# A change to a kernel

A Trainium2 kernel in Tile. Each change is traced through the code before it is run; then its result is given, and at the end why.

## The inputs

From the reference program:

~~~python
D_MODEL = 2048
BATCH = 1
SEQ = 256
DEPTH = 2
CHUNK = 64
N_META = 16
N_MIXERS = 2
N_MLA = (DEPTH + N_MIXERS - 1) // N_MIXERS
N_LRU = DEPTH // N_MIXERS
MLA_HEADS = 16
Q_LORA = 512
KV_LORA = 512
QK_NOPE = 128
QK_ROPE = 64
V_HEAD = 128
ROPE_THETA = 10000.0
Q_BLOCK = 128
D_RNN = D_MODEL
RNN_BLOCKS = 16
RNN_BW = D_RNN // RNN_BLOCKS
CONV_W = 4
LRU_C = 8.0
D_FF = -(-8 * D_MODEL // (3 * 256)) * 256
RMS_EPS = 1e-6
NEG_BIG = -1e30
kernel_name = 'hybrid_mla_rglru_streaming_trunk'
~~~

The reference program's inputs, by name, type and shape:

~~~text
x: float32 [1, 256, 2048]
meta_tokens: float32 [16, 2048]
norm_mix: float32 [2, 2048]
norm_ffn: float32 [2, 2048]
norm_final: float32 [2048]
mla_w_in: float32 [1, 2048, 1088]
mla_q_norm: float32 [1, 512]
mla_kv_norm: float32 [1, 512]
mla_w_uq: float32 [1, 512, 3072]
mla_w_ukv: float32 [1, 512, 4096]
mla_w_o: float32 [1, 2048, 2048]
lru_w_in: float32 [1, 2048, 4096]
lru_conv_w: float32 [1, 4, 2048]
lru_conv_b: float32 [1, 2048]
lru_w_gate_a: float32 [1, 16, 128, 128]
lru_b_gate_a: float32 [1, 16, 128]
lru_w_gate_x: float32 [1, 16, 128, 128]
lru_b_gate_x: float32 [1, 16, 128]
lru_lambda: float32 [1, 2048]
lru_w_o: float32 [1, 2048, 2048]
ffn_w_gu: float32 [2, 2048, 11264]
ffn_w_down: float32 [2, 5632, 2048]
~~~

## The kernel

This version passes the check below.

~~~python
from contextlib import ExitStack
import numpy as np
import concourse.bass as bass
import concourse.tile as tile
from concourse import mybir
from concourse._compat import with_exitstack
F32 = mybir.dt.float32
F32R = mybir.dt.float32r
AF = mybir.ActivationFunctionType
ALU = mybir.AluOpType
P = 128
D = 2048
KD = D // P
SEQ = 256
META = 16
T = SEQ + META
CHUNK = 64
HEADS = 16
LORA = 512
KL = LORA // P
NOPE = 128
ROPE = 64
VH = 128
DFF = 5632
NF = DFF // P
CONV_W = 4
EPS = 1e-6
NEG = -1e30
SCALE = (NOPE + ROPE) ** -0.5
LRU_C = 8.0
FGROUPS = [(0, 16), (16, 32), (32, 44)]
LRU_GROUP = 4
QA, QB, QC = 0, META, META + 2 * CHUNK
VEC = {}
_n = 0
for _name, _w in [("gm0", KD), ("gf0", KD), ("gm1", KD), ("gf1", KD), ("gfin", KD),
                  ("qn", KL), ("kvn", KL), ("cw", CONV_W * KD), ("cb", KD),
                  ("ba", KD), ("bx", KD), ("lam", KD)]:
    VEC[_name] = _n
    _n += _w
NVEC = _n
CST = {}
_n = 0
for _name, _w in [("id", P), ("km", 2)]:
    CST[_name] = (_n, _n + _w)
    _n += _w
NCST = _n
RAW_BUFS = 6
W_BUFS = 6
@with_exitstack
def trunk(ctx: ExitStack, tc: tile.TileContext, a: dict):
    nc = tc.nc
    ctx.enter_context(tc.manual_schedule())
    cpool = ctx.enter_context(tc.tile_pool(name="cpool", bufs=1))
    xpool = ctx.enter_context(tc.tile_pool(name="xpool", bufs=1))
    wpool = ctx.enter_context(tc.tile_pool(name="wpool", bufs=3))
    tmp = ctx.enter_context(tc.tile_pool(name="tmp", bufs=2))
    ps_acc = ctx.enter_context(tc.tile_pool(name="ps_acc", bufs=4, space=bass.MemoryType.PSUM))
    vec = cpool.tile([P, NVEC], F32, name="vec")
    cst = cpool.tile([P, NCST], F32, name="cst")
    ones = cpool.tile([P, P], F32, name="ones")
    nc.gpsimd.memset(ones, 1.0)
    def v(name, i=0, n=1):
        c = VEC[name] + i
        return vec[:, c:c + n]
    def c(name):
        lo, hi = CST[name]
        return cst[:, lo:hi]
    ident = c("id")
    specs = []
    def add(ap, idx, cuts=None):
        base = len(specs)
        for i in idx:
            n = ap.shape[2]
            cc = cuts or (0, n // 2, n)
            for lo, hi in zip(cc, cc[1:]):
                specs.append((ap[i][:, lo:hi], hi - lo))
        return base
    b_win = add(a["w_in"], range(2 * KL + 1))
    b_att = len(specs)
    for j in range(HEADS // 2):
        add(a["w_att"], [j], [P * KL * x for x in (0, 2, 4, 5, 7)])
    b_wo = add(a["w_o"], range(KD))
    def add_ffn(l):
        gb, db = [], []
        for g, (f0, f1) in enumerate(FGROUPS):
            gb.append(add(a["w_gu"], range((l * NF + f0) * 2, (l * NF + f1) * 2)))
            db.append(add(a[f"w_dn{g}"], range(l * KD, (l + 1) * KD)))
        return gb, db
    ffn0 = add_ffn(0)
    b_xb, b_yb = {}, {}
    for n0 in range(0, KD, LRU_GROUP):
        for e, d in enumerate((b_xb, b_yb)):
            for n in range(n0, n0 + LRU_GROUP):
                d[n] = add(a["w_lin"], [2 * n + e])
    b_lo = add(a["w_lo"], range(KD))
    ffn1 = add_ffn(1)
    RAW, W, GATE = {}, {}, {}
    def tt(name, tag=None, bufs=None, n=T, dt=F32, pool=None):
        return (pool or tmp).tile([P, n], dt, tag=tag or name, name=name, bufs=bufs)
    def split(src, xh, xl):
        nc.scalar.copy(xh, src)
        nc.vector.tensor_tensor(xl, src, xh.bitcast(F32), op=ALU.subtract)
    def split_x(src, g, x, lo=0):
        xh, xl = x[0], x[1]
        nc.scalar.activation(xh[:, lo:], src[:, lo:], AF.Copy, scale=g)
        nc.vector.scalar_tensor_tensor(xl[:, lo:], src[:, lo:], g, xh[:, lo:].bitcast(F32),
                                       op0=ALU.mult, op1=ALU.subtract)
    def load(i):
        if i < len(specs):
            ap, n = specs[i]
            RAW[i] = wpool.tile([P, n], F32, tag="raw", name=f"raw{i}", bufs=RAW_BUFS)
            nc.sync.dma_start(out=RAW[i], in_=ap)
    def split_hi(i):
        if i < len(specs):
            W[i] = [wpool.tile([P, specs[i][1]], F32R, tag="wh", name=f"wh{i}", bufs=W_BUFS), None]
            nc.scalar.copy(W[i][0], RAW[i])
    def split_lo(i):
        if i < len(specs):
            wl = W[i][1] = wpool.tile([P, specs[i][1]], F32R, tag="wl", name=f"wl{i}", bufs=W_BUFS)
            nc.vector.tensor_tensor(wl, RAW.pop(i), W[i][0].bitcast(F32), op=ALU.subtract)
    def done(i):
        W.pop(i)
        split_hi(i + W_BUFS)
        split_lo(i + W_BUFS - 1)
        load(i + W_BUFS - 1 + RAW_BUFS)
    def mm3(ps, w, off, xs, ks, first, last, t0=0, both=False):
        wh, wl = w
        for j, k in enumerate(ks):
            x = xs[k]
            lo = (off + j) * P
            if both:
                nc.tensor.matmul(ps, lhsT=wh[:, lo:lo + P], rhs=x.both[:, :, t0:T], start=(k == first), stop=False)
                nc.tensor.matmul(ps[:, :T - t0], lhsT=wl[:, lo:lo + P], rhs=x[0][:, t0:T], start=False,
                                 stop=(k == last))
                continue
            xh, xl = x[0][:, t0:T], x[1][:, t0:T]
            nc.tensor.matmul(ps, lhsT=wh[:, lo:lo + P], rhs=xh, start=(k == first), stop=False)
            nc.tensor.matmul(ps, lhsT=wh[:, lo:lo + P], rhs=xl, start=False, stop=False)
            nc.tensor.matmul(ps, lhsT=wl[:, lo:lo + P], rhs=xh, start=False, stop=(k == last))
    def product(ps, i, xs, nk, t0=0, both=False, between=None):
        out = ps if both else ps[:, :T - t0]
        mm3(out, W[i], 0, xs, range(nk // 2), 0, nk - 1, t0, both)
        done(i)
        if between is not None:
            between()
        mm3(out, W[i + 1], 0, xs, range(nk // 2, nk), 0, nk - 1, t0, both)
    def acc_tile(name):
        return ps_acc.tile([P, 512], F32, tag="acc", name=name)
    class SumSq:
        def __init__(self, name, lo=0):
            self.name, self.lo = name, lo
            self.parts = {}
            self.n = 0
        def add(self, src, e=0):
            lo = self.lo
            square = nc.scalar.square
            if e == 2:
                square = lambda o, i: nc.gpsimd.tensor_tensor(o, i, i, op=ALU.mult)
            if e not in self.parts:
                acc = tt(f"ss{e}_{self.name}", tag="ssacc", bufs=2)
                self.parts[e] = acc[:, lo:]
                square(self.parts[e], src[:, lo:])
            else:
                sq = tt("sq", bufs=2)
                square(sq[:, lo:], src[:, lo:])
                eng = nc.vector if e == 1 else nc.gpsimd
                eng.tensor_tensor(self.parts[e], self.parts[e], sq[:, lo:], op=ALU.add)
            self.n += 1
        def newton(self, var, y, q):
            nc.vector.reciprocal(q, var)
            nc.scalar.activation(y, q, AF.Sqrt)
            nc.vector.tensor_tensor(q, y, y, op=ALU.mult)
            nc.vector.tensor_tensor(q, q, var, op=ALU.mult)
            nc.vector.tensor_scalar(q, q, -0.5, 1.5, op0=ALU.mult, op1=ALU.add)
        def variance(self, out, ps):
            nc.vector.tensor_scalar(out, ps, 1.0 / (self.n * P), EPS, op0=ALU.mult, op1=ALU.add)
        def rstd(self, out, pool, tag):
            lo = self.lo
            ps = pool.tile([P, 512], F32, tag=tag, name=f"ssps_{self.name}")
            accs = list(self.parts.values())
            for i, acc in enumerate(accs):
                nc.tensor.matmul(ps[:, lo:T], lhsT=ones, rhs=acc, start=(i == 0), stop=(i == len(accs) - 1))
            var, y, q = (tt(t, bufs=1)[:, lo:] for t in ("var", "rsy", "rsq"))
            self.variance(var, ps[:, lo:T])
            self.newton(var, y, q)
            nc.vector.tensor_tensor(out[:, lo:], y, q, op=ALU.mult)
        def rstd_soon(self, out, pool, tag):
            lo = self.lo
            NQ = -(-(T - lo) // P)
            NQ += (T - lo) % NQ != 0
            n = (T - lo) // NQ
            ps = pool.tile([P, 512], F32, tag=tag, name=f"ssps_{self.name}")
            accs = list(self.parts.values())
            for j in range(NQ):
                for i, acc in enumerate(accs):
                    nc.tensor.matmul(ps[:n, T + j:T + j + 1], lhsT=acc[:, j * n:(j + 1) * n], rhs=ones[:, 0:1],
                                     start=(i == 0), stop=(i == len(accs) - 1))
            var, y, q = (tt(t, n=4, bufs=1)[:n, :NQ] for t in ("vars", "rsys", "rsqs"))
            self.variance(var, ps[:n, T:T + NQ])
            self.newton(var, y, q)
            nc.vector.tensor_tensor(y, y, q, op=ALU.mult)
            diag = tt("diag", bufs=1)[:n, :NQ * n].rearrange("p (j t) -> p j t", j=NQ)
            nc.vector.tensor_tensor(diag, ident[:n, None, :n].broadcast_to([n, NQ, n]),
                                    y[:, :, None].broadcast_to([n, NQ, n]), op=ALU.mult)
            def end():
                nc.tensor.matmul(ps[:, lo:T], lhsT=ones[:n], rhs=diag, start=True, stop=True)
                nc.scalar.copy(out[:, lo:], ps[:, lo:T])
                return ps[:, lo:T]
            return end
    class Pair:
        def __init__(self, pool, name, tag=None, bufs=None):
            self.both = pool.tile([P, 2, T], F32R, name=name, tag=tag or name, bufs=bufs)
        def __getitem__(self, i):
            return self.both[:, i, :]
    def total(ps):
        low = tt("low", n=SEQ, bufs=2)
        nc.scalar.copy(low, ps[:, SEQ:2 * SEQ])
        return low, ps[:, :SEQ]
    hall = xpool.tile([P, KD, T], F32, name="hall")
    h = [hall[:, k, :] for k in range(KD)]
    X = [Pair(xpool, f"x{k}") for k in range(KD)]
    Y = [Pair(xpool, f"y{k}") for k in range(2 * KL)]
    rstd = xpool.tile([P, T], F32, name="rstd")
    half = KD // 2
    M0 = 3
    for i in range(2 * M0):
        RAW[i] = wpool.tile([P, half * P], F32, tag="raw", name=f"raw{i}", bufs=RAW_BUFS)
        W[i] = [wpool.tile([P, half * P], F32R, tag=t, name=f"{t}{i}", bufs=W_BUFS) for t in ("wh", "wl")]
    nc.sync.dma_start(out=vec, in_=a["vec"])
    parts = [(0, 1), (1, 3), (3, 5), (5, 8), (8, 12), (12, 16)]
    for k0, k1 in parts:
        i, b = divmod(k0, half)
        sl = slice(b * P, (b + k1 - k0) * P)
        nc.sync.dma_start(out=hall[:, k0:k1, :], in_=a["hT"][:, k0:k1, :])
        for j in range(i, 2 * M0, 2):
            nc.sync.dma_start(out=RAW[j][:, sl], in_=specs[j][0][:, sl])
    for i in range(2 * M0, RAW_BUFS):
        load(i)
    nc.sync.dma_start(out=cst, in_=a["cst"])
    warm = acc_tile("warm")
    for i in range(8):
        nc.tensor.matmul(warm[:, :P], lhsT=ones, rhs=ones, start=True, stop=True)
    ss = SumSq("n0")
    LATE = (3, 6, 9, 11, 13, 15)
    first = [acc_tile(f"win{m}") for m in range(M0)]
    for k0, k1 in parts:
        i, b = divmod(k0, half)
        sl = slice(b * P, (b + k1 - k0) * P)
        split(RAW[i][:, sl], W[i][0][:, sl], W[i][1][:, sl])
        for k in range(k0, k1):
            split_x(h[k], v("gm0", k), X[k])
            if k not in LATE:
                ss.add(h[k], 2)
        for j in range(i + 2, 2 * M0, 2):
            split(RAW[j][:, sl], W[j][0][:, sl], W[j][1][:, sl])
        for m in range(M0):
            mm3(first[m][:, :T], W[i + 2 * m], b, X, range(k0, k1), 0, KD - 1)
    for i in range(W_BUFS):
        RAW.pop(i)
        load(i + RAW_BUFS)
    def refill(i):
        W.pop(i)
        split_hi(i + W_BUFS)
        if i:
            split_lo(i + W_BUFS - 1)
            load(i + W_BUFS - 1 + RAW_BUFS)
    refill(0)
    refill(1)
    for k in LATE:
        ss.add(h[k], 1)
    nc.vector.tensor_tensor(ss.parts[2], ss.parts[2], ss.parts.pop(1), op=ALU.add)
    refill(2)
    att = ctx.enter_context(ExitStack())
    apool = att.enter_context(tc.tile_pool(name="apool", bufs=1))
    ps_s = att.enter_context(tc.tile_pool(name="ps_s", bufs=2, space=bass.MemoryType.PSUM))
    CQ, CK = Y[:KL], Y[KL:]
    cst2 = apool.tile([P, 2, T], F32, name="cst2")
    nc.sync.dma_start(out=cst2, in_=a["rope"])
    rstd_q = apool.tile([P, T], F32, name="rstd_q")
    rstd_k = apool.tile([P, T], F32, name="rstd_k")
    cosq = apool.tile([P, T], F32, name="cosq")
    sinq = apool.tile([P, T], F32, name="sinq")
    kr = [apool.tile([P, T], F32, name=f"kr{i}") for i in range(2)]
    NST = 3
    mxs = [apool.tile([P, 3], F32, name=f"mxs{i}") for i in range(NST)]
    sms = [apool.tile([P, 3], F32, name=f"sms{i}") for i in range(NST)]
    for t in mxs + sms:
        nc.gpsimd.memset(t, 1.0)
    def rope(ps, cs, sn, out):
        sw = tt("sw", bufs=2, pool=apool)
        nc.scalar.copy(sw[0:64], ps[64:128, :T])
        nc.scalar.copy(sw[64:128], ps[0:64, :T])
        nc.vector.tensor_tensor(out, ps[:, :T], cs, op=ALU.mult)
        nc.gpsimd.tensor_tensor(sw, sw, sn, op=ALU.mult)
        nc.gpsimd.tensor_tensor(out, out, sw, op=ALU.add)
    krs = []
    ssc = {"q": SumSq("cq"), "k": SumSq("ck")}
    def win_out(m, ps):
        cc = tt(f"cc{m}", tag="cc", bufs=4, pool=apool)
        nc.vector.tensor_tensor(cc, ps[:, :T], rstd, op=ALU.mult)
        return cc
    def win_split(m, cc):
        which = "q" if m < KL else "k"
        split_x(cc, v("qn" if which == "q" else "kvn", m % KL), Y[m])
        ssc[which].add(cc)
    def win_rope(ps):
        cosk, sink = tt("cosk", bufs=1, pool=apool), tt("sink", bufs=1, pool=apool)
        nc.gpsimd.tensor_tensor(cosk, cst2[:, 0, :], rstd, op=ALU.mult)
        nc.gpsimd.tensor_tensor(sink, cst2[:, 1, :], rstd, op=ALU.mult)
        krf = tt("krf", bufs=1, pool=apool)
        rope(ps, cosk, sink, krf)
        krs.append(krf)
    first.append(acc_tile(f"win{M0}"))
    b = b_win + 2 * M0
    mm3(first[M0][:, :T], W[b], 0, X, range(half), 0, KD - 1)
    end = ss.rstd_soon(rstd, ps_s, "s")
    refill(3)
    mm3(first[M0][:, :T], W[b + 1], 0, X, range(half, KD - 2), 0, KD - 1)
    end()
    mm3(first[M0][:, :T], W[b + 1], half - 2, X, range(KD - 2, KD), 0, KD - 1)
    ccs = [win_out(m, ps) for m, ps in enumerate(first)]
    for m, cc in enumerate(ccs):
        win_split(m, cc)
        if m < 2:
            refill(4 + m)
    done(b)
    done(b + 1)
    for m in range(M0 + 1, 2 * KL + 1):
        ps = acc_tile(f"win{m}")
        b = b_win + 2 * m
        product(ps, b, X, KD)
        if m == 2 * KL:
            end = ssc["k"].rstd_soon(rstd_k, ps_s, "s")
            win_rope(ps)
        else:
            win_split(m, win_out(m, ps))
        done(b + 1)
        if m == KL + 1:
            ssc["q"].rstd(rstd_q, ps_s, "s")
            nc.gpsimd.tensor_tensor(cosq, cst2[:, 0, :], rstd_q, op=ALU.mult)
            nc.gpsimd.tensor_tensor(sinq, cst2[:, 1, :], rstd_q, op=ALU.mult)
    qT, qrT, kT, vT, probs = {}, {}, {}, {}, {}
    def project(hd, w, off, xs, rs, tag, bufs):
        ps = acc_tile(f"{tag}{hd}")
        mm3(ps[:, :T], w, off, xs, range(KL), 0, KL - 1)
        if tag == "qr":
            out = tt(f"qr{hd}", tag=tag, bufs=bufs, pool=apool)
            rope(ps, cosq, sinq, out)
            return out
        out = tt(f"{tag}{hd}", tag=tag, bufs=bufs, pool=apool)
        nc.vector.tensor_tensor(out, ps[:, :T], rs, op=ALU.mult)
        return out
    TILES = [(QA, QB), (QB, QC), (QC, T)]
    def scores(hd):
        j, e = divmod(hd, 2)
        ps = ps_s.tile([P, 512], F32, tag="s", name=f"s{hd}")
        out = []
        off = 0
        for q0, q1 in TILES[::-1]:
            rows, nk = q1 - q0, q1
            sc = ps[:rows, off:off + nk]
            off += nk
            nc.tensor.matmul(sc, lhsT=qT[hd][:, q0:q1], rhs=kT[hd][:, :nk], start=True, stop=False)
            nc.tensor.matmul(sc, lhsT=qrT[j][:, q0:q1], rhs=kr[e][:, :nk], start=False, stop=True)
            out.append(sc)
        return out[::-1]
    def softmax_in(hd, sc):
        mx, sm = mxs[hd % NST], sms[hd % NST]
        pr = []
        for i in (2, 1, 0):
            rows, nk = sc[i].shape
            if i:
                blk = sc[i][:CHUNK, nk - CHUNK:nk]
                nc.vector.tensor_scalar(blk, blk, NEG, None, op0=ALU.add)
            nc.vector.reduce_max(mx[:rows, i:i + 1], sc[i], axis=mybir.AxisListType.X)
        nc.vector.tensor_scalar(mx, mx, -SCALE, None, op0=ALU.mult)
        for i in (2, 1, 0):
            rows, nk = sc[i].shape
            p = apool.tile([P, nk], F32, tag=f"p{i}", name=f"p{i}_{hd}", bufs=2)
            nc.scalar.activation(p[:rows], sc[i], AF.Exp, bias=mx[:rows, i:i + 1], scale=SCALE,
                                 accum_out=sm[:rows, i:i + 1])
            pr.append(p)
        probs[hd] = pr[::-1]
    def softmax_out(hd):
        sm = sms[hd % NST]
        nc.vector.reciprocal(sm, sm)
        for i, (q0, q1) in enumerate(TILES):
            rows = q1 - q0
            p = probs[hd][i]
            nc.vector.tensor_scalar(p[:rows], p[:rows], sm[:rows, i:i + 1], None, op0=ALU.mult)
    def transposes(hd):
        pa, pb, pc = probs.pop(hd)
        vv = vT.pop(hd)
        t1 = ps_s.tile([P, 512], F32, tag="t1", name=f"t1_{hd}", bufs=1)
        t2 = ps_s.tile([P, 512], F32, tag="t2", name=f"t2_{hd}", bufs=1)
        def tr(out, in_):
            n = in_.shape[0]
            nc.tensor.transpose(out, in_, ident[:n, :n])
        tr(t1[:, 0:128], vv[:, QB:QC])
        tr(t2[:, 0:128], vv[:, QC:T])
        tr(t2[:META, 128:256], vv[:, QA:QB])
        tr(t1[:, 128:256], pb[:, QB:QC])
        tr(t1[:, 256:384], pc[:, QB:QC])
        tr(t1[:, 384:512], pc[:, QC:T])
        tr(t2[:META, 256:384], pb[:, QA:QB])
        tr(t2[:META, 384:512], pc[:, QA:QB])
        ta = acc_tile(f"pv{hd}")
        tr(ta[:META, 384:384 + META], pa[:META, QA:QB])
        s1 = apool.tile([P, 512], F32, tag="s1", name=f"s1_{hd}", bufs=2)
        s2 = apool.tile([P, P], F32, tag="s2", name=f"s2_{hd}", bufs=2)
        s3 = apool.tile([META, P + T], F32, tag="s3", name=f"s3_{hd}", bufs=2)
        nc.scalar.copy(s3[:, 0:P], t2[:META, 128:256])
        nc.scalar.copy(s3[:, P + QB:P + T], t2[:META, 256:512])
        nc.scalar.copy(s2, t2[:, 0:128])
        nc.scalar.copy(s1, t1)
        nc.scalar.copy(s3[:, P:P + QB], ta[:META, 384:384 + META])
        return ta, s1, s2, s3
    def pv(hd, st):
        ps, s1, s2, s3 = st
        nc.tensor.matmul(ps[:, QA:T], lhsT=s3[:, 0:P], rhs=s3[:, P:P + T], start=True, stop=False)
        nc.tensor.matmul(ps[:, QB:T], lhsT=s1[:, 0:128], rhs=s1[:, 128:384], start=False, stop=False)
        nc.tensor.matmul(ps[:, QC:T], lhsT=s2, rhs=s1[:, 384:512], start=False, stop=True)
        split(ps[:, :T], X[hd][0], X[hd][1])
    for step in range(HEADS):
        j, e = divmod(step, 2)
        iq, ik = b_att + 4 * j + 2 * e, b_att + 4 * j + 2 * e + 1
        st = None
        if step >= 2:
            st = transposes(step - 2)
        if step >= 1:
            softmax_in(step - 1, scores(step - 1))
        qT[step] = project(step, W[iq], 0, CQ, rstd_q, "q", 2)
        if step >= 1:
            softmax_out(step - 1)
        if e == 0:
            qrT[j] = project(j, W[iq], KL, CQ, None, "qr", 2)
        if step == 0:
            for i in range(2):
                nc.scalar.activation(kr[i], krs[0], AF.Copy, scale=c("km")[:, i:i + 1])
            end()
        done(iq)
        kT[step] = project(step, W[ik], 0, CK, rstd_k, "k", 2)
        if st is not None:
            pv(step - 2, st)
        vT[step] = project(step, W[ik], KL, CK, rstd_k, "v", 3)
        done(ik)
    half = HEADS // 2
    st = transposes(HEADS - 2)
    softmax_in(HEADS - 1, scores(HEADS - 1))
    pend = [acc_tile(f"lr{b_wo}_{m}") for m in range(2)]
    def part(m, k0, k1):
        i = b_wo + 2 * m + k0 // half
        mm3(pend[m][:, :T], W[i], k0 % half, X, range(k0, k1), 0, HEADS - 1)
    part(0, 0, half)
    done(b_wo)
    softmax_out(HEADS - 1)
    pv(HEADS - 2, st)
    part(0, half, HEADS - 2)
    st = transposes(HEADS - 1)
    part(1, 0, half)
    pv(HEADS - 1, st)
    part(1, half, HEADS - 2)
    part(0, HEADS - 2, HEADS)
    part(1, HEADS - 2, HEADS)
    att.close()
    bpool = ctx.enter_context(tc.tile_pool(name="bpool", bufs=2))
    ps_x = ctx.enter_context(tc.tile_pool(name="ps_x", bufs=4, space=bass.MemoryType.PSUM))
    for k in range(2 * KL, KD):
        Y.append(Pair(bpool, f"y{k}", bufs=1))
    def linear_residual(base, xs, nk, gname, out, ss_, lo, pend=()):
        for m in range(KD):
            b = base + 2 * m
            if m < len(pend):
                ps, both = pend[m], False
            else:
                ps = acc_tile(f"lr{base}_{m}")
                both = lo > 0 and not (out is None and m == KD - 1)
                product(ps, b, xs, nk, lo, both)
            if both:
                low, high = total(ps)
                nc.gpsimd.tensor_tensor(h[m][:, lo:], low, h[m][:, lo:], op=ALU.add)
                nc.vector.tensor_tensor(h[m][:, lo:], high, h[m][:, lo:], op=ALU.add)
            else:
                nc.vector.tensor_tensor(h[m][:, lo:], ps[:, :T - lo], h[m][:, lo:], op=ALU.add)
            if out is not None:
                split_x(h[m], v(gname, m), out[m], lo=lo)
            if ss_ is not None:
                last = out is None and m == KD - 1
                ss_.add(h[m], 1 if last else 0)
                if out is None and not last:
                    nc.scalar.activation(h[m][:, lo:], h[m][:, lo:], AF.Copy, scale=v(gname, m))
            if m < len(pend):
                done(b if m else b + 1)
            if m >= len(pend) or m:
                done(b + 1)
    ss = SumSq("f0")
    linear_residual(b_wo, X, HEADS, "gf0", Y, ss, 0, pend)
    def ffn(bases, ss_, gnext, out, lo):
        gb, db = bases
        for g, (f0, f1) in enumerate(FGROUPS):
            for i in range(f1 - f0):
                b = gb[g] + 4 * i
                ps = acc_tile(f"g{b}")
                product(ps, b, Y, KD, lo, lo > 0)
                if g == 0 and i == 0:
                    ss_.rstd(rstd, ps_x, "gate")
                gs = tt("gs", tag="ys", bufs=4, pool=bpool)
                sl = tt("sl", tag="sg0", bufs=4, pool=bpool)
                if lo:
                    low, high = total(ps)
                    nc.vector.tensor_tensor(gs[:, lo:], high, low, op=ALU.add)
                    nc.gpsimd.tensor_tensor(gs[:, lo:], gs[:, lo:], rstd[:, lo:], op=ALU.mult)
                else:
                    nc.vector.tensor_tensor(gs, ps[:, :T], rstd, op=ALU.mult)
                nc.scalar.activation(sl[:, lo:], gs[:, lo:], AF.Silu)
                nc.gpsimd.tensor_tensor(sl[:, lo:], sl[:, lo:], rstd[:, lo:], op=ALU.mult)
                done(b + 1)
                ps = acc_tile(f"u{b}")
                product(ps, b + 2, Y, KD, lo, lo > 0)
                hid = tt("hid", tag="sg1", bufs=4, pool=bpool)
                if lo:
                    low, high = total(ps)
                    nc.vector.tensor_tensor(hid[:, lo:], high, low, op=ALU.add)
                    nc.vector.tensor_tensor(hid[:, lo:], hid[:, lo:], sl[:, lo:], op=ALU.mult)
                else:
                    nc.vector.tensor_tensor(hid, ps[:, :T], sl, op=ALU.mult)
                split(hid[:, lo:], X[i][0][:, lo:], X[i][1][:, lo:])
                done(b + 3)
            last = g == len(FGROUPS) - 1
            nss = SumSq(f"n{db[g]}", lo) if last else None
            linear_residual(db[g], X, f1 - f0, gnext if last else None, out if last else None, nss, lo)
        return nss
    c8 = cpool.tile([P, KD], F32, name="c8")
    nc8 = cpool.tile([P, KD], F32, name="nc8")
    def decay_rates():
        z = tt("z", n=KD, bufs=1)
        e1 = tt("e1", n=KD, bufs=1)
        e2 = tt("e2", n=KD, bufs=1)
        sp = tt("sp", n=KD, bufs=1)
        nc.vector.tensor_scalar(z, v("lam", 0, KD), -1.0, None, op0=ALU.mult)
        nc.scalar.activation(e1, z, AF.Abs)
        nc.scalar.activation(e1, e1, AF.Exp, scale=-1.0)
        nc.vector.tensor_scalar(e2, e1, 2.0, None, op0=ALU.add)
        nc.vector.reciprocal(e2, e2)
        nc.vector.tensor_tensor(e1, e1, e2, op=ALU.mult)
        nc.vector.tensor_tensor(e2, e1, e1, op=ALU.mult)
        NT = 9
        nc.vector.tensor_scalar(sp, e2, 1.0 / (2 * NT + 1), 1.0 / (2 * NT - 1), op0=ALU.mult, op1=ALU.add)
        for i in range(NT - 2, -1, -1):
            nc.vector.tensor_tensor(sp, sp, e2, op=ALU.mult)
            nc.vector.tensor_scalar(sp, sp, 1.0 / (2 * i + 1), None, op0=ALU.add)
        nc.vector.tensor_tensor(sp, sp, e1, op=ALU.mult)
        nc.vector.tensor_scalar(z, z, 0.0, None, op0=ALU.max)
        nc.vector.scalar_tensor_tensor(sp, sp, 2.0, z, op0=ALU.mult, op1=ALU.add)
        nc.vector.tensor_scalar(c8, sp, LRU_C, None, op0=ALU.mult)
        nc.vector.tensor_scalar(nc8, sp, -LRU_C, None, op0=ALU.mult)
    decay_rates()
    ss = ffn(ffn0, ss, "gm1", Y, 0)
    LO = META
    xcs, xsp, sig, yss, a2 = {}, {}, {}, {}, {}
    pads = [bpool.tile([P, T + CONV_W - 1], F32, name=f"pad{i}", bufs=1) for i in range(2)]
    for t in pads:
        nc.gpsimd.memset(t[:, :CONV_W - 1], 0.0)
    def conv(n, ps):
        xb = pads[n % 2]
        nc.vector.tensor_tensor(xb[:, CONV_W - 1:], ps[:, :T], rstd, op=ALU.mult)
        xc = tt(f"xc{n}", tag="xc", bufs=4, pool=bpool)
        nc.scalar.activation(xc, xb[:, CONV_W - 1:], AF.Identity, scale=v("cw", (CONV_W - 1) * KD + n),
                             bias=v("cb", n))
        for i in range(CONV_W - 1):
            nc.vector.scalar_tensor_tensor(xc, xb[:, i:i + T], v("cw", i * KD + n), xc, op0=ALU.mult, op1=ALU.add)
        xcs[n] = xc
    def gate_load(n):
        if n < KD:
            RAW["gate", n] = wpool.tile([P, 2 * P], F32, tag="gr", name=f"gr{n}", bufs=3)
            nc.sync.dma_start(out=RAW["gate", n], in_=a["w_gate"][n])
    def gate_split(n):
        GATE[n] = [wpool.tile([P, 2 * P], F32R, tag=t, name=f"{t}{n}", bufs=2) for t in ("gh", "gl")]
        split(RAW.pop(("gate", n)), *GATE[n])
    def conv_split(n):
        xsp[n] = [tt(f"{t}{n}", tag=t, dt=F32R, pool=bpool) for t in ("xch", "xcl")]
        split(xcs[n], *xsp[n])
    def gates(n):
        (xch, xcl), (gh, gl) = xsp.pop(n), GATE.pop(n)
        out = []
        for e, bname in enumerate(("ba", "bx")):
            ps = ps_x.tile([P, 512], F32, tag="gate", name=f"gate{n}_{e}")
            lo = e * P
            nc.tensor.matmul(ps[:, :T], lhsT=gh[:, lo:lo + P], rhs=xch, start=True, stop=False)
            nc.tensor.matmul(ps[:, :T], lhsT=gh[:, lo:lo + P], rhs=xcl, start=False, stop=False)
            nc.tensor.matmul(ps[:, :T], lhsT=gl[:, lo:lo + P], rhs=xch, start=False, stop=True)
            s = tt(f"sg{e}_{n}", tag=f"sg{e}", bufs=4, pool=bpool)
            nc.scalar.activation(s, ps[:, :T], AF.Sigmoid, bias=v(bname, n))
            out.append(s)
        nc.gpsimd.tensor_tensor(out[1], out[1], xcs[n], op=ALU.mult)
        sig[n] = out
    def tanhs(ns):
        for n in ns:
            nc.scalar.activation(xcs[n], sig[n][0], AF.Tanh, scale=c8[:, n:n + 1])
    def exps(ns):
        for n in ns:
            nc.scalar.activation(sig[n][0], sig[n][0], AF.Exp, scale=nc8[:, n:n + 1])
        for n in ns:
            a2[n] = tt(f"a2_{n}", tag="a2", bufs=4, pool=bpool)
            nc.gpsimd.tensor_tensor(a2[n], sig[n][0], sig[n][0], op=ALU.mult)
    def powers(ns):
        for n in ns:
            nc.vector.scalar_tensor_tensor(xcs[n], a2[n], 1.0, xcs[n], op0=ALU.add, op1=ALU.mult)
    def roots(ns):
        for n in ns:
            nc.scalar.activation(xcs[n], xcs[n], AF.Sqrt)
    def scans(ns):
        for n in ns:
            nc.vector.tensor_tensor(sig[n][1], xcs[n], sig[n][1], op=ALU.mult)
            nc.vector.tensor_tensor_scan(xcs[n], sig[n][0], sig[n][1], 0.0, op0=ALU.mult, op1=ALU.add)
    def merge(ns, eng):
        for n in ns:
            nc.scalar.activation(yss[n][:, LO:], yss[n][:, LO:], AF.Gelu_apprx_tanh)
            eng.tensor_tensor(yss[n][:, LO:], yss[n][:, LO:], xcs[n][:, LO:], op=ALU.mult)
    def out_split(ns):
        for n in ns:
            split(yss[n][:, LO:], X[n][0][:, LO:], X[n][1][:, LO:])
    ends = []
    gate_load(0)
    gate_load(1)
    for n0 in range(0, KD, LRU_GROUP):
        ns = range(n0, n0 + LRU_GROUP)
        for slot in range(2 * LRU_GROUP):
            n = n0 + slot % LRU_GROUP
            left = slot < LRU_GROUP
            ps = acc_tile(f"{'xb' if left else 'yb'}{n}")
            i = (b_xb if left else b_yb)[n]
            def between(slot=slot):
                if n0 + slot == 0:
                    ends.append(ss.rstd_soon(rstd, ps_x, "gate"))
                if 2 <= slot < 2 + LRU_GROUP:
                    gates(n0 + slot - 2)
                if slot == LRU_GROUP + 1:
                    tanhs(ns)
                if slot == LRU_GROUP + 2:
                    powers(ns)
                if slot == LRU_GROUP + 3:
                    scans(ns)
                    merge(ns[:-1], nc.gpsimd)
            both = not left and slot < 2 * LRU_GROUP - 1
            product(ps, i, Y, KD, 0 if left else LO, both, between)
            if 1 <= slot <= LRU_GROUP:
                conv_split(n - 1 if left else n0 + LRU_GROUP - 1)
            if n == 0 and left:
                ends.pop()()
            if left:
                conv(n, ps)
                gate_load(n + 2)
                gate_split(n)
            else:
                yss[n] = ys = tt(f"ys{n}", tag="ys", bufs=4, pool=bpool)
                if both:
                    low, high = total(ps)
                    nc.vector.tensor_tensor(ys[:, LO:], high, low, op=ALU.add)
                    nc.gpsimd.tensor_tensor(ys[:, LO:], ys[:, LO:], rstd[:, LO:], op=ALU.mult)
                else:
                    nc.vector.tensor_tensor(ys[:, LO:], ps[:, :SEQ], rstd[:, LO:], op=ALU.mult)
            if slot == LRU_GROUP + 1:
                exps(ns)
            if slot == LRU_GROUP + 2:
                roots(ns)
            if slot == LRU_GROUP + 3:
                out_split(ns[:-1])
                merge(ns[-1:], nc.vector)
                out_split(ns[-1:])
            done(i + 1)
    ss = SumSq("f1", LO)
    linear_residual(b_lo, X, KD, "gf1", Y, ss, LO)
    ss = ffn(ffn1, ss, "gfin", None, LO)
    scale = ss.rstd_soon(rstd, ps_x, "gate")()
    m = KD - 1
    nc.scalar.activation(h[m][:, LO:], h[m][:, LO:], AF.Copy, scale=v("gfin", m))
    cuts = [0, 1, 3, 6, 9, 12, 16]
    for q, (k0, k1) in enumerate(zip(cuts, cuts[1:])):
        ot = wpool.tile([P, k1 - k0, SEQ], F32, tag="raw", name=f"ot{q}", bufs=RAW_BUFS)
        eng, r = (nc.vector, scale) if q != 4 else (nc.gpsimd, rstd[:, LO:])
        eng.tensor_tensor(ot, hall[:, k0:k1, LO:], r[:, None, :].broadcast_to([P, k1 - k0, SEQ]), op=ALU.mult)
        nc.sync.dma_start(out=a["out"][:, k0:k1, :], in_=ot)
def _tiles(w, cols):
    k = w.shape[0] // P
    w = w[:, cols] if cols is not None else w
    m = w.shape[1] // P
    return np.ascontiguousarray(w.reshape(k, P, m, P).transpose(2, 1, 0, 3).reshape(m, P, k * P))
def _cols(x):
    return x.reshape(-1, P).T
def _rope():
    pos = np.arange(T, dtype=np.float32)
    inv = (np.float32(10000.0) ** (-np.arange(0, ROPE, 2, dtype=np.float32) / np.float32(ROPE))).astype(np.float32)
    ang = (pos[None, :] * inv[:, None]).astype(np.float32)
    j = np.arange(P) % 32
    sign = np.where(np.arange(P) < 64, np.float32(-1), np.float32(1))
    return np.stack([np.cos(ang)[j], np.sin(ang)[j] * sign[:, None]], 1).astype(np.float32)
def _constants():
    cst = np.zeros((P, NCST), np.float32)
    cst[:, slice(*CST["id"])] = np.eye(P, dtype=np.float32)
    km = ((np.arange(P) // 32) % 2)
    lo, hi = CST["km"]
    cst[:, lo] = km == 0
    cst[:, lo + 1] = km == 1
    return cst
def _pack(i):
    hT = np.concatenate([i["meta_tokens"], i["x"][0]], 0).T.reshape(KD, P, T).transpose(1, 0, 2)
    vec = np.concatenate(
        [_cols(i["norm_mix"][0]), _cols(i["norm_ffn"][0]), _cols(i["norm_mix"][1]), _cols(i["norm_ffn"][1]),
         _cols(i["norm_final"]), _cols(i["mla_q_norm"][0]), _cols(i["mla_kv_norm"][0]),
         _cols(i["lru_conv_w"][0].reshape(-1)), _cols(i["lru_conv_b"][0]),
         _cols(i["lru_b_gate_a"][0].reshape(-1)), _cols(i["lru_b_gate_x"][0].reshape(-1)),
         _cols(i["lru_lambda"][0])], 1)
    kr = 2 * LORA + np.arange(ROPE)
    dup = np.concatenate([kr[:32], kr[:32], kr[32:], kr[32:]])
    win_cols = np.concatenate([np.arange(2 * LORA), dup])
    uq = []
    hw = NOPE + ROPE
    for j in range(HEADS // 2):
        a_, b_ = 2 * j * hw, (2 * j + 1) * hw
        ra, rb = a_ + NOPE + np.arange(ROPE), b_ + NOPE + np.arange(ROPE)
        uq += [a_ + np.arange(NOPE), np.concatenate([ra[:32], rb[:32], ra[32:], rb[32:]]), b_ + np.arange(NOPE)]
    uq = _tiles(i["mla_w_uq"][0], np.concatenate(uq)).reshape(HEADS // 2, 3, P, KL * P)
    ukv = _tiles(i["mla_w_ukv"][0], None).reshape(HEADS // 2, 4, P, KL * P)
    att = np.concatenate([uq[:, :2], ukv[:, :2], uq[:, 2:], ukv[:, 2:]], 1)
    att = att.transpose(0, 2, 1, 3).reshape(HEADS // 2, P, 7 * KL * P)
    ga = i["lru_w_gate_a"][0]
    gx = i["lru_w_gate_x"][0]
    gate = np.stack([ga, gx], 1).transpose(0, 2, 1, 3).reshape(KD, P, 2 * P)
    lin = i["lru_w_in"][0].reshape(D, 2, KD, P).transpose(0, 2, 1, 3).reshape(D, 2 * D)
    gu, dn = [], [[], [], []]
    for l in range(2):
        gu.append(_tiles(i["ffn_w_gu"][l].reshape(D, 2, NF, P).transpose(0, 2, 1, 3).reshape(D, 2 * DFF), None))
        for g, (f0, f1) in enumerate(FGROUPS):
            dn[g].append(_tiles(i["ffn_w_down"][l][f0 * P:f1 * P], None))
    out = {
        "hT": hT, "vec": vec, "cst": _constants(), "rope": _rope(),
        "w_in": _tiles(i["mla_w_in"][0], win_cols),
        "w_att": att,
        "w_o": _tiles(i["mla_w_o"][0], None),
        "w_gu": np.concatenate(gu), "w_lin": _tiles(lin, None), "w_gate": gate,
        "w_lo": _tiles(i["lru_w_o"][0], None),
    }
    for g in range(3):
        out[f"w_dn{g}"] = np.concatenate(dn[g])
    return {k: np.ascontiguousarray(x) for k, x in out.items()}
def kernel(**inputs):
    import concourse.bacc as bacc
    from concourse.bass_utils import run_bass_kernel_spmd
    nc = bacc.Bacc("TRN2", target_bir_lowering=False, num_devices=1)
    packed = _pack({k: np.asarray(x) for k, x in inputs.items()})
    arrays, aps = {}, {}
    for name, x in packed.items():
        arrays[f"in_{name}"] = x
        aps[name] = nc.dram_tensor(f"in_{name}", x.shape, mybir.dt.from_np(x.dtype), kind="ExternalInput").ap()
    aps["out"] = nc.dram_tensor("out_0", (P, KD, SEQ), F32, kind="ExternalOutput").ap()
    with tile.TileContext(nc) as tc:
        trunk(tc, aps)
    r = run_bass_kernel_spmd(nc, [arrays], core_ids=[0])
    got = np.asarray(r.results[0]["out_0"])
    return np.ascontiguousarray(got.transpose(2, 1, 0).reshape(1, SEQ, D))
~~~

## The check

Each version is built for the chip and then run in the instruction-level simulator with its race detector on. The run must end, and the outputs must be finite and agree with the reference within bounds. A version can fail by a data race, a semaphore race, a deadlock, NaN or inf, wrong values, a read of memory that it has not written, or a refusal by the build. The simulator fills memory that was never written with NaN and refuses most reads of bytes that still belong to an earlier tile. Tile gives a tile its slot at its first write; tiles of one tag take their slots in the order in which the code first writes them, while other ready work may be reordered; a deadlock over slots is found when the kernel is built. The race detector takes semaphore waits and drains, with what follows from them, as order. Queue order serves between TensorE's matmuls and transposes, except in the row-tile case below; on another engine it does not order a compute instruction's write after an earlier compute instruction's read, whatever the distance. It also counts as data races, when nothing orders them, two engines on one PSUM bank and 32-partition quadrant, reads included; two matmuls from different row tiles of one tiling mode into one bank and quadrant; and two Pool instructions in which different Q7 cores both read or both write the same 16 partitions, the cores being counted from each operand's start partition. A wait on an engine's compute instruction covers its earlier compute instructions. Most reads of SBUF or PSUM bytes last written under another tensor's name are refused, padding included.

## Change 1, to the kernel above

~~~diff
--- before.py
+++ after.py
@@ -282,6 +282,8 @@
     cosq = apool.tile([P, T], F32, name="cosq")
     sinq = apool.tile([P, T], F32, name="sinq")
     kr = [apool.tile([P, T], F32, name=f"kr{i}") for i in range(2)]
+    krh = apool.tile([P, T], F32R, name="krh")
+    krl = [apool.tile([P, T], F32R, name=f"krl{i}") for i in range(2)]
     NST = 3
     mxs = [apool.tile([P, 3], F32, name=f"mxs{i}") for i in range(NST)]
     sms = [apool.tile([P, 3], F32, name=f"sms{i}") for i in range(NST)]
@@ -297,7 +299,7 @@
     krs = []
     ssc = {"q": SumSq("cq"), "k": SumSq("ck")}
     def win_out(m, ps):
-        cc = tt(f"cc{m}", tag="cc", bufs=4, pool=apool)
+        cc = tt(f"cc{m}", tag="v", bufs=3, pool=apool)
         nc.vector.tensor_tensor(cc, ps[:, :T], rstd, op=ALU.mult)
         return cc
     def win_split(m, cc):
@@ -305,10 +307,10 @@
         split_x(cc, v("qn" if which == "q" else "kvn", m % KL), Y[m])
         ssc[which].add(cc)
     def win_rope(ps):
-        cosk, sink = tt("cosk", bufs=1, pool=apool), tt("sink", bufs=1, pool=apool)
+        cosk, sink = (tt(t, tag=t[-1], bufs=2, pool=apool) for t in ("cosq", "sink"))
         nc.gpsimd.tensor_tensor(cosk, cst2[:, 0, :], rstd, op=ALU.mult)
         nc.gpsimd.tensor_tensor(sink, cst2[:, 1, :], rstd, op=ALU.mult)
-        krf = tt("krf", bufs=1, pool=apool)
+        krf = tt("krf", tag="qr", bufs=2, pool=apool)
         rope(ps, cosk, sink, krf)
         krs.append(krf)
     first.append(acc_tile(f"win{M0}"))
@@ -344,13 +346,31 @@
     def project(hd, w, off, xs, rs, tag, bufs):
         ps = acc_tile(f"{tag}{hd}")
         mm3(ps[:, :T], w, off, xs, range(KL), 0, KL - 1)
+        out = tt(f"{tag}{hd}", tag=tag, bufs=bufs, pool=apool)
         if tag == "qr":
-            out = tt(f"qr{hd}", tag=tag, bufs=bufs, pool=apool)
             rope(ps, cosq, sinq, out)
-            return out
-        out = tt(f"{tag}{hd}", tag=tag, bufs=bufs, pool=apool)
-        nc.vector.tensor_tensor(out, ps[:, :T], rs, op=ALU.mult)
+        else:
+            nc.vector.tensor_tensor(out, ps[:, :T], rs, op=ALU.mult)
         return out
+    def two(src, tag, bufs):
+        n = src.shape[1]
+        ids.append(tag)
+        ab = [apool.tile([P, n], F32R, tag=f"{tag}{i}", name=f"{tag}{i}_{len(ids)}", bufs=bufs) for i in range(2)]
+        nc.scalar.copy(ab[0], src)
+        nc.gpsimd.tensor_tensor(ab[1], src, ab[0].bitcast(F32), op=ALU.subtract)
+        return ab
+    ids = []
+    q2, k2, qr2 = {}, {}, {}
+    def two_rope(j):
+        src = qrT[j][:, QC:T]
+        for e in range(2):
+            t = apool.tile([P, T - QC], F32R, tag=f"qq{e}", name=f"qq{e}_{j}", bufs=2)
+            nc.scalar.copy(t, src)
+            for r in (0, 64):
+                own, other = r + 32 * e, r + 32 * (1 - e)
+                nc.vector.tensor_tensor(t[other:other + 32], src[own:own + 32], t[own:own + 32].bitcast(F32),
+                                        op=ALU.subtract)
+            qr2[2 * j + e] = t
     TILES = [(QA, QB), (QB, QC), (QC, T)]
     def scores(hd):
         j, e = divmod(hd, 2)
@@ -361,9 +381,15 @@
             rows, nk = q1 - q0, q1
             sc = ps[:rows, off:off + nk]
             off += nk
+            out.append(sc)
+            if q0 == QC:
+                (qh, ql), (kh, kl), qq = q2.pop(hd), k2.pop(hd), qr2.pop(hd)
+                prods = [(qh, kh), (qh, kl), (ql, kh), (qq, krh), (qq, krl[e])]
+                for i, (l, r) in enumerate(prods):
+                    nc.tensor.matmul(sc, lhsT=l, rhs=r, start=(i == 0), stop=(i == len(prods) - 1))
+                continue
             nc.tensor.matmul(sc, lhsT=qT[hd][:, q0:q1], rhs=kT[hd][:, :nk], start=True, stop=False)
             nc.tensor.matmul(sc, lhsT=qrT[j][:, q0:q1], rhs=kr[e][:, :nk], start=False, stop=True)
-            out.append(sc)
         return out[::-1]
     def softmax_in(hd, sc):
         mx, sm = mxs[hd % NST], sms[hd % NST]
@@ -431,16 +457,25 @@
         if step >= 1:
             softmax_in(step - 1, scores(step - 1))
         qT[step] = project(step, W[iq], 0, CQ, rstd_q, "q", 2)
+        q2[step] = two(qT[step][:, QC:T], "q2", 2)
         if step >= 1:
             softmax_out(step - 1)
         if e == 0:
             qrT[j] = project(j, W[iq], KL, CQ, None, "qr", 2)
         if step == 0:
+            end()
+            krf, rest = krs[0], tt("krr", tag="qr", bufs=2, pool=apool)
+            nc.scalar.copy(krh, krf)
             for i in range(2):
-                nc.scalar.activation(kr[i], krs[0], AF.Copy, scale=c("km")[:, i:i + 1])
-            end()
+                nc.scalar.activation(kr[i], krf, AF.Copy, scale=c("km")[:, i:i + 1])
+            nc.gpsimd.tensor_tensor(rest, krf, krh.bitcast(F32), op=ALU.subtract)
+            for i in range(2):
+                nc.gpsimd.tensor_scalar(krl[i], rest, c("km")[:, i:i + 1], None, op0=ALU.mult)
         done(iq)
         kT[step] = project(step, W[ik], 0, CK, rstd_k, "k", 2)
+        k2[step] = two(kT[step], "k2", 2)
+        if e == 0:
+            two_rope(j)
         if st is not None:
             pv(step - 2, st)
         vT[step] = project(step, W[ik], KL, CK, rstd_k, "v", 3)
~~~

### Trace

1. The hunks, in order.
 - Hunk 1 adds `krh` [128,272] and `krl[0..1]`, F32R, in `apool`.
 - Hunk 2 moves `cc{m}` from tag `cc` (4 slots) to tag `v` (3 slots).
 - Hunk 3 moves cosk to tag `q`, sink to tag `k` and krf to tag `qr`, two slots each (`t[-1]` gives "q" and "k").
 - Hunk 4 refactors `project`. It adds `two` (tags q20, q21, k20, k21) and `two_rope` (tags qq0, qq1), two slots each.
 - Hunk 5 makes the QC tile of `scores` five F32R matmuls.
 - Hunk 6 calls `two` and `two_rope`, moves `end()` forward, and writes krh, `rest` (krr, tag `qr`, two slots), kr and krl.

2. Space, in bytes per partition.
 - Pools outside `apool`: cpool about 2048; xpool 17408+34816+17408+1088 = 70720; wpool 3×24576+3072+4096 = 80896; tmp about 11104. The sum is 164768.
 - Old `apool`: 40256. Removed: cc 4352 and cosk, sink, krf 3264. Added: krh and krl 3264, q2 2048, k2 4352, qq 2048. The new size is 44352, so the total is 209120.
 - The limit is about 208 KiB, which leaves about 3,700.
 - The later `bpool` (Y 17408, ys, sg0, sg1, xc and a2 at 4352 each, xch and xcl 4352, pads 2240) is 45760. It sits on the same base once `att.close()` has run, for 210528 in the version that passes. Space closes.

3. Tag `v` in the win phase. `ccs = [win_out(m, ps) for m, ps in enumerate(first)]` runs over four tiles, because `first` has M0 = 3 entries plus win3.
 - cc0, cc1 and cc2 take the three slots. cc3's first write is a VectorE `tensor_tensor`, written before any `win_split`.
 - cc0 is freed after `split_x` (ScalarE, then VectorE `scalar_tensor_tensor`) and the ScalarE square.
 - If VectorE keeps the written order, which the name `manual_schedule` suggests, cc3 waits for cc0 while cc0's VectorE reader stands behind cc3. That is a cycle.
 - If ready work may move ahead, the splits of cc0 depend on nothing of cc3 and can go first.
 - This place is therefore a likely hang, but its certainty rests on the mode of the scheduler. It stays open.

4. Tags `q` and `k`. The first writes in `q` are cosk, q0, q1, and so on. cosk is last read in `rope` inside `win_rope`, before q1 needs its slot. Tag `k` has the same form with sink, k0, k1. Neither reader needs a later tile of its tag. Closed.

5. Tag `qr`, two slots. The first writes in code order are:
 - krf: `nc.vector.tensor_tensor(out, ps[:, :T], cs, op=ALU.mult)` in `win_rope`. Slot 0.
 - qr0: `qrT[j] = project(j, W[iq], KL, CQ, None, "qr", 2)` at step 0. Slot 1.
 - krr: `nc.gpsimd.tensor_tensor(rest, krf, krh.bitcast(F32), op=ALU.subtract)`, also at step 0.
 
 Which slot can krr take? Slot 0 is free only when every reader of krf has finished. The instruction that first writes krr reads krf itself, so krf cannot be released before that instruction. Slot 0 is unavailable to it.

6. Slot 1 then has to come from qr0.
 - Its readers are `src = qrT[j][:, QC:T]` in `two_rope(0)` at step 0, and `lhsT=qrT[j][:, q0:q1]` in `scores(0)` at step 1 and `scores(1)` at step 2, since j = 0 for both heads.
 - `scores(0)` walks `TILES[::-1]`, so the QC tile is first. Its last product is `(qq, krl[e])`.
 - krl[0] is written by `nc.gpsimd.tensor_scalar(krl[i], rest, ...)`, which reads krr.
 - The QB and QA matmuls that read qr0 follow this product on TensorE, in the same PSUM tile and bank.
 - The chain closes on itself: krr's write waits for qr0's release; qr0's release waits for the QB and QA matmuls; these stand behind the krl product; that product waits for krl; krl waits for krr.

7. Could reordering break this cycle?
 - The QB and QA matmuls of heads 0 and 1 do not read krl. They would have to pass the fifth QC matmul, and for head 1 a second one, on TensorE.
 - The Trainium skill says matmuls start and complete in program order on TensorE, so once the queue is written in code order nothing passes.
 - A reordering at build would have to move matmuls past earlier writes of the same PSUM tile. The printed code gives no sign of that, and its careful placement of calls points to the written order.
 - The three-way overlap of krf, qr0 and krr on two slots stands.

8. Operands of `two_rope`.
 - `src[own:own + 32]` and `t[own:own + 32]` start in the same quadrant, 0 or 64 for e = 0 and 32 or 96 for e = 1. This avoids the hang the Trainium skill describes on the VectorE page for two SBUF inputs in different quadrants.
 - The output goes to another quadrant, at a start that is a multiple of 32. `nc.scalar.copy(t, src)` writes all of t first, so no byte is unwritten. Legal.

9. Values of the five products.
 - The rotated key rows are doubled by `dup`, so rows 0-31 equal rows 32-63. qq holds the high part in the head's own rows and the low part in the other rows.
 - `(qq, krh)` gives high·high plus low·high. `(qq, krl[e])`, masked to the own rows by `km`, gives high·low.
 - The nope part has the usual three products. One `start` and one `stop` cover the group. The shapes are 128 by 272, within a bank (272+144+16 = 432 columns). The arithmetic is right.

10. GpSimd operands. `two` reads `src` and `ab[0]`, both in SBUF. krr and krl are in SBUF too, and the scalar comes from `cst`, also SBUF. No PSUM is touched by GpSimd, so the rule against it is kept. krr is read by the same 16-partition cores that wrote it, since all operands start at partition 0.

11. The moved `end()`. It reads the k statistic's `ps` and `diag` and writes rstd_k before `project(..., rstd_k, "k", 2)`. The order is still write before read. Closed.

12. Ranking.
 - The win-phase cc tag with four tiles on three slots is met first in the code. It hangs if VectorE keeps the written order.
 - The `qr` tag holds krf, qr0 and krr at once on two slots, with krr's own writer reading krf and qr0's readers behind krl. This one does not depend on the order of the splits.
 - Both are cycles over slots, which the build finds. Space, operands and values close, so a build that stops on a deadlock is forecast.

Verdict before the run: it deadlocks (chance of passing: 4 in 100).

### Result

The version deadlocked.

~~~text
DeadlockException: Deadlock detected!
Tile cc3_552 (needed by I-553, InstTensorTensor from kernel.py::303) is waiting for a slot of tag 'v' of pool 'apool' (bufs=3); all of that tag's slots are held by cc0_546, cc1_548, cc2_550.
Tile raw15_562 (needed by I-563, InstDMACopy from kernel.py::113) is waiting for a slot of tag 'raw' of pool 'wpool' (bufs=6); all of that tag's slots are held by raw10_407, raw11_409, raw12_417, raw13_441, raw14_518, raw9_405.
If the tiles on a line above must be live at the same time, raise bufs= for their tag or give some of them another tag.
  line 793, in kernel: with tile.TileContext(nc) as tc:
~~~

## Trying a fix

Step 3 found it: `cc3_552` at line 303 needs a fourth `v` slot; `cc0_546`, `cc1_548` and `cc2_550` hold three. `raw15_562` merely waits for `raw9_405`, split behind cc3. Four slots are needed. Steps 5 to 7's unreported `krr` needs another tag; `sw` rotates freely.

~~~diff
--- before.py
+++ after.py
@@ -300,5 +300,5 @@
     ssc = {"q": SumSq("cq"), "k": SumSq("ck")}
     def win_out(m, ps):
-        cc = tt(f"cc{m}", tag="v", bufs=3, pool=apool)
+        cc = tt(f"cc{m}", tag="v", bufs=4, pool=apool)
         nc.vector.tensor_tensor(cc, ps[:, :T], rstd, op=ALU.mult)
         return cc
@@ -465,5 +465,5 @@
         if step == 0:
             end()
-            krf, rest = krs[0], tt("krr", tag="qr", bufs=2, pool=apool)
+            krf, rest = krs[0], tt("krr", tag="sw", bufs=2, pool=apool)
             nc.scalar.copy(krh, krf)
             for i in range(2):
@@ -479,5 +479,5 @@
         if st is not None:
             pv(step - 2, st)
-        vT[step] = project(step, W[ik], KL, CK, rstd_k, "v", 3)
+        vT[step] = project(step, W[ik], KL, CK, rstd_k, "v", 4)
         done(ik)
     half = HEADS // 2
~~~

Four `v` slots hold cc0 to cc3, so the splits and raw9's release can follow. `krr` takes the `sw` slot that krf's rope has finished with; its own readers need no later `sw` tile. `apool` grows by 1088 to 45440 bytes, still below the later 45760 of `bpool`, so space should hold. What remains is a hidden fault in the new F32R score products or `two_rope`, whose operands and values recount correctly; a pass is likely. Chance of passing: 87 in 100.

The patched version passed the check.

The pass confirms that the two changes together clear the build and the check; no run tested the `krr` hunk alone, and the patched version was not run on a chip. "Four slots are needed" is too strong: three serve if cc0 is split before cc3 is written. Likewise a third `qr` slot would serve for `krr`. The patch cures the fault for the check and gives up 1088 bytes of the saved space.

## Why change 1 failed

The check's statement gives the deciding rule: a tile takes its slot at its first write, and a deadlock over slots is found at build. When a writer needs a slot whose last reader is written behind it on the same engine, and the written order is kept, neither can go. Before the change, `cc` had a tag of its own with `bufs=4`, one slot for each tile in `first`.

On a chip. The build stops while the instructions are being ordered, so no program exists and nothing reaches a chip.

The trace in hindsight. The forecast was right, and step 3 decided it. The byte sums of step 2 recompute to 209120 and 210528.

Step 3 left the cycle open on whether ready work may move ahead; the result settles that it does not here. Step 7 leaned on the same assumption, partly by a guess from the placement of calls.

Steps 5 and 6 named a second fault, in tag `qr`. The code bears it out, but the message reports only the earlier stop, and no run had it by itself. The patched version lacks it, with `krr` on tag `sw`.

To carry over. When a change moves tiles to a shared tag with fewer slots, count the first writes that come before the first tile's last reader in written order. Do so for every tile on the tag, including a temporary whose writer reads an older tile of that tag; that write counts too. More first writes than slots deadlock where all of that tag's slots are held and each holder has a reader that is the waiting write itself, or that waits for it through queue order or data, also across engines.
